# A change to a kernel

A Trainium2 kernel in raw Bass. Each change is traced through the code before it is run; then its result is given, and at the end why.

## The inputs

From the reference program:

~~~python
D_MODEL = 2048
BATCH = 1
SEQ = 256
DEPTH = 1
ATT_HEAD_DIM = 128
ATT_HEADS_PER_GROUP = 8
DILATION_GROUPS = ((128, 1), (512, 4), (2048, 16))
N_ATT_GROUPS = len(DILATION_GROUPS)
ATT_GROUP_WIDTH = ATT_HEADS_PER_GROUP * ATT_HEAD_DIM
ROPE_DIM = ATT_HEAD_DIM // 4
ROPE_THETA = 500000.0
ATT_BLOCK = 128
RET_HEADS = 8
RET_QK_DIM = D_MODEL // 16
RET_V_DIM = 2 * RET_QK_DIM
RET_CHUNK = 128
RET_ROT_BASE = 10000.0
N_EXPERT_GROUPS = 4
EXPERTS_PER_GROUP = 8
N_EXPERTS = N_EXPERT_GROUPS * EXPERTS_PER_GROUP
TOP_K = 2
EXPERT_HIDDEN = D_MODEL // 4
MOE_BLOCK = 128
ALPHA = (2.0 * DEPTH) ** 0.25
BETA = (8.0 * DEPTH) ** -0.25
LN_EPS = 1e-5
NEG_INF = -1e30
IN_SPLITS = (N_ATT_GROUPS * ATT_GROUP_WIDTH,) * 3 + (RET_HEADS * RET_QK_DIM,) * 2 + (RET_HEADS * RET_V_DIM,) * 2 + (D_MODEL,) * 2
IN_WIDTH = sum(IN_SPLITS)
kernel_name = "hybrid_dilated_attn_retention_hmoe_deepnorm"
_drawn_inputs = setup_inputs
def setup_inputs(seed: int = 0) -> dict:
    key = jax.random.key(seed)
    ks = jax.random.split(key, 17)
    f32 = jnp.float32
    L, D = DEPTH, D_MODEL
    nrm = lambda k, shape, scale: jax.random.normal(k, shape, f32) * scale
    return {
        "x": nrm(ks[0], (BATCH, SEQ, D), 1.0),
        "positions": jnp.broadcast_to(jnp.arange(SEQ, dtype=jnp.int32), (BATCH, SEQ)),
        "w_in": nrm(ks[1], (L, D, IN_WIDTH), D ** -0.5),
        "w_branch_attn": nrm(ks[2], (L, ATT_GROUP_WIDTH, D), ATT_GROUP_WIDTH ** -0.5),
        "w_branch_ret": nrm(ks[3], (L, RET_HEADS * RET_V_DIM, D), (RET_HEADS * RET_V_DIM) ** -0.5),
        "w_out": nrm(ks[4], (L, D, D), BETA * D ** -0.5),
        "ln1_scale": 1.0 + nrm(ks[5], (L, D), 0.02),
        "ln1_bias": nrm(ks[6], (L, D), 0.02),
        "w_group_router": nrm(ks[7], (L, D, N_EXPERT_GROUPS), D ** -0.5),
        "b_group_router": nrm(ks[8], (L, N_EXPERT_GROUPS), 0.01),
        "w_expert_router": nrm(ks[9], (L, N_EXPERT_GROUPS, D, EXPERTS_PER_GROUP), D ** -0.5),
        "b_expert_router": nrm(ks[10], (L, N_EXPERT_GROUPS, EXPERTS_PER_GROUP), 0.01),
        "w_expert_gate": nrm(ks[11], (L, N_EXPERTS, D, EXPERT_HIDDEN), D ** -0.5),
        "w_expert_up": nrm(ks[12], (L, N_EXPERTS, D, EXPERT_HIDDEN), D ** -0.5),
        "w_expert_down": nrm(ks[13], (L, N_EXPERTS, EXPERT_HIDDEN, D), BETA * EXPERT_HIDDEN ** -0.5),
        "ln2_scale": 1.0 + nrm(ks[14], (L, D), 0.02),
        "ln2_bias": nrm(ks[15], (L, D), 0.02),
    }
def setup_inputs(seed=0):
    import zlib
    import numpy as np
    out = dict(_drawn_inputs(seed))
    spreads = {}
    factors = {'b_group_router': 18.636, 'b_expert_router': 8.0, 'ln2_scale': 7.768, 'ln2_bias': 7.664}
    for name, (base, spread) in spreads.items():
        noise = np.random.default_rng([zlib.crc32(name.encode()), seed]).standard_normal(out[name].shape)
        drawn = base * np.exp(spread * noise) if base else spread * noise
        out[name] = __import__('jax').numpy.asarray(drawn.astype(out[name].dtype))
    for name, factor in factors.items():
        out[name] = (out[name] * factor).astype(out[name].dtype)
    return out
~~~

## The kernel

This version passes the check below. Parts that the changes do not touch are left out, as marked.

~~~python
import math
from contextlib import ExitStack
import numpy as np
import concourse.bass as bass
from concourse import mybir
F32 = mybir.dt.float32
F32R = mybir.dt.float32r
I32 = mybir.dt.int32
U32 = mybir.dt.uint32
ALU = mybir.AluOpType
ACT = mybir.ActivationFunctionType
AX_X = mybir.AxisListType.X
P = 128
SEQ = 256
TOK = SEQ // P
D = 2048
KD = D // P
CH = 512
# ... lines 19 to 28 left out
NE, NGRP, EPG = 32, 4, 8
HID = 512
# ... lines 31 to 69 left out
ATT_AT = [65, 86, 98, 110]
RET_AT = [121 + 6 * h for h in range(HH)]
EARLY_ROTS = [c for c in ROTS if CHUNKS[c][0] in ("qa", "ka")]
TURNS = sorted([(READ[c] + 3 + (0 if c in EARLY_ROTS else 3 * t), "chunk", c, t) for c in ROTS for t in range(TOK)]
               + [(ATT_AT[h] + 13, "head", h, 0) for h in range(HH)])
NT = len(TURNS)
BR_TILES = (AW + RW) // P // KT
BR = 4 * BR_TILES
OUT = 4 * TPC
T2 = 2 * TILES
T3 = T2 + BR
T4 = T3 + OUT
NA = AW // P // KT
def branch_tile(n):
    j, i = divmod(n, BR_TILES)
    if j < 3:
        return (j, True, i) if i < NA else (j, False, i - NA)
    return (j, False, i) if i < BR_TILES - NA else (j, True, i - BR_TILES + NA)
A_END = [BR_TILES * j + NA - 1 for j in range(3)] + [BR - 1]
R_END_AT = [BR_TILES * (j + 1) - 1 for j in range(3)] + [BR - 1 - NA]
M_PAIRS = {-1: 0, 0: 1, 1: 2, 2: 3, 3: 4, 4: 5, 7: 6, 8: 7}
M_READ = {6: 0, 7: 1}
def out_pair(j):
    return 2 * ((j + 1) % 2)
def ret_bank(j):
    return 6 if j == 3 else 2
KQ = 8
UNITS = 6
GU = 4
KB2 = KH // (UNITS - GU)
QS = KD // KQ
X_BANKS = 6
X_AFTER = ((0,), (1,), (2, 3), (4, 5), (6, 7))
ANGLES_AT, TRIG_AT, TABLES_AT = (4, 5, 6), 7, 8
PAIRS = 4
def place(kind, e):
    return 3 * e + (-1, 0, 4)[kind]
ORDER = sorted((place(kind, e), kind, e) for e in range(2 * PAIRS) for kind in range(3))
def loads_until(kind, k, parts):
    at = place(kind, k)
    return sum(1 for p, kd, _ in ORDER if p <= at and p % PAIRS == at % PAIRS and kd in parts)
LAST_PLACES = {(2, NE - 3): 3, (2, NE - 2): 0, (0, NE - 1): 1, (1, NE - 1): 2, (2, NE - 1): 3}
LAST_PAIR = LAST_PLACES[2, NE - 1]
MORE_PAIRS = (1, 2, 3)
ALL_LOADS = [[sum(1 for e in range(NE) for kind in range(3)
                  if LAST_PLACES.get((kind, e), place(kind, e) % PAIRS) == q
                  and (c == 0 or kind < 2 or e >= NE - 3)) for c in range(2)] for q in range(PAIRS)]
EARLY = {14: (2, 0, 0), 30: (0, 0, 0)}
ROUTER_AT = (3, 4, 5, 6, 7, 8, 9)
WR_LOADS = 1 + NGRP + 2 * 2 + 2
Z_TURN = {11: 0, 18: 1, 26: 2}
Z_COPY = {n + 2: j for n, j in Z_TURN.items()}
# ... lines 122 to 127 stand in the diff
C_INV = C_ID + P
NI = ROT_A + ROT_R
C_FIRST = C_INV + NI
C_TRI = C_FIRST
C_QS = C_TRI + P
C_KS = C_QS + 2 * TOK * HH
C_MASK = C_KS + 2 * TOK * HH
C_END = C_MASK + KEYS
R_IOTA = 0
R_U = R_IOTA + ASSIGN
R_ONE = R_U + P
R_E = R_ONE + P
R_P = R_E + NE
R_ROW = R_P + 1
R_ID = R_ROW + 1
R_END = R_ID + P
def constants():
    t = np.arange(P)
    first = np.zeros((P, C_END), np.float32)
    col = C_MASK
    for tile in range(TOK):
        q = tile * P + t[:, None]
        k = np.arange((tile + 1) * P)[None, :]
        for window, dilation in GROUPS:
            ok = (k <= q) & (q - k <= window) & ((q - k) % dilation == 0)
            first[:, col:col + k.size] = np.where(ok, 0.0, NEG)
            col += k.size
    first[:, C_ID:C_ID + P] = np.eye(P)
    first[:, C_TRI:C_TRI + P] = t[:, None] <= t[None, :]
    inv_a = 500000.0 ** (-np.arange(0, 2 * ROT_A, 2) / (2 * ROT_A))
    inv_r = 10000.0 ** (-np.linspace(0.0, 1.0, ROT_R))
    first[:, C_INV:C_INV + NI] = np.concatenate([inv_a, inv_r])
    gamma = 1.0 - 2.0 ** (-5.0 - np.arange(HEADS))
    n = (np.arange(TOK)[None, :] * P + t[:, None]).astype(np.float64)
    for half in range(2):
        for tile in range(TOK):
            for h in range(HH):
                at = (half * TOK + tile) * HH + h
                g = gamma[half * HH + h]
                first[:, C_QS + at] = g ** n[:, tile]
                first[:, C_KS + at] = g ** -n[:, tile] * DH ** -0.5
    route = np.zeros((P, R_END), np.float32)
    route[:, R_IOTA:R_IOTA + ASSIGN] = np.arange(ASSIGN)
    route[:, R_U:R_U + P] = t[:, None] < t[None, :]
    route[:, R_ONE:R_ONE + P] = 1.0
    route[:, R_E:R_E + NE] = np.arange(NE)
    route[:, R_P] = t
    route[:, R_ROW] = t % ROWS
    route[:, R_ID:R_ID + P] = np.eye(P)
    return first, route
def build(nc, x, positions, w_in, w_branch_attn, w_branch_ret, w_out, ln1_scale, ln1_bias,
          w_group_router, b_group_router, w_expert_router, b_expert_router, w_expert_gate,
# ... lines 180 to 244 left out
    ZACC = at("ZACC", 0, [TOK, D])
    WT0 = [at(f"WT0_{c}", kb, [8 * CH]) for c, kb in enumerate((0, 24))]
    RC = at("RC", 196, [R_END])
# ... lines 248 to 323 left out
    GS = at("GS", 31, [SEQ], F32R)
# ... lines 325 to 331 left out
    WROW = at("WROW", 200.4, [1])
# ... lines 333 to 336 left out
    LN2_AT = slice(ROWS, ROWS + QD)
    GS29 = at("GS29", 196.25, [SEQ], F32R)
    GS30 = at("GS30", 197.25, [SEQ], F32R)
    W29 = at("W29", 200.44, [1])
# ... lines 341 to 400 left out
    y_act, y_dve, g_ready, spread, added = (sem("y_act"), sem("y_dve"), sem("g_ready"),
                                            sem("spread"), sem("added"))
# ... lines 403 to 407 left out
    half_weight, slots_ready, slots_summed, idx_ready = (
        sem("half_weight"), sem("slots_ready"), sem("slots_summed"), sem("idx_ready"))
# ... lines 410 to 462 left out
    GU_BANK, HT_BANK, Y_BANK, XE_BANK, SPREAD = 0, 1, 2, 3, 4
# ... lines 464 to 473 left out
    def _(sp):
        def load_x(q):
            if q == 0:
                for part, done in ((0, x_first), (1, x_landed[0])):
                    cols = slice(part * SEQ, (part + 1) * SEQ)
                    sp.dma_start(XN[:, :, cols], x_rows[:, :, cols]).then_inc(done, 16)
# ... lines 480 to 552 left out
        for n in range(OUT):
# ... lines 554 to 561 left out
            if n == 11:
                sp.wait_ge(m_turned, 8)
                sp.dma_start(RC[:], route_consts).then_inc(rc_landed, 16)
# ... lines 565 to 569 left out
        def load_apart(c, j0, j1):
            cols = slice(j0 * HID, j1 * HID)
            sp.dma_start(WT0[c][:, cols], (gate_w, up_w)[c][:, 0, 1, cols]).then_inc(t_landed[c], 16)
# ... lines 573 to 590 left out
        for part in range(4):
            if part < 3:
                sp.wait_ge(gu_part, part + 1)
            else:
                sp.wait_ge(gu_used, GU + 2)
            at_p = slice(2 * part * HID, (2 * part + 2) * HID)
            if part < 3:
                sp.dma_start(W[q][:, 0, at_p], gate_w[:, 1, 1, (2 * part + 2) * HID:(2 * part + 4) * HID]).then_inc(
                    (part_landed, part_landed, w_landed[q][0])[part], 16)
            sp.dma_start(W[q][:, 1, at_p], up_w[:, 1, 1, at_p]).then_inc(
                w_landed[q][1] if part == 3 else part_landed, 16)
# ... lines 602 to 635 left out
        for part in range(2):
            for c in range(2):
                cols = slice(part * 4 * HID, (part + 1) * 4 * HID)
                sp.dma_start(W[q][:, c, cols], (gate_w, up_w)[c][:, NE - 1, 1, cols]).then_inc(
                    (w_landed[q][c], late_landed[c])[part], 16)
# ... lines 641 to 645 left out
        def store_rows(run):
            for n in range(2):
                cols = slice(n * 2 * CH, (n + 1) * 2 * CH)
                sp.wait_ge(normed, 4 * run + 2 * n + 2)
                sp.dma_start(out_rows[:, :, cols], OB[:, :, cols]).then_inc(stored, 16)
# ... lines 651 to 669 left out
    def _(pe):
# ... lines 671 to 673 left out
        def keep_busy(bank, count, left, right):
            for _ in range(count):
                pe.matmul(PS[:, bank], left, right, start=True, stop=True)
        pe.wait_ge(warm_ready, 1)
        keep_busy(0, 3, SM[:, 0:P], SM[:, P:P + CH])
# ... lines 679 to 693 left out
        keep_busy(0, 1, SM[:, 0:P], SM[:, P:P + CH])
# ... lines 695 to 830 left out
        rid = RC[:, R_ID:R_ID + P]
        NR = NGRP + NE
        def turn_z(j, t):
            for b in range(4):
                mm = pe.transpose(PS[:, (7 if b < 2 else 3) if j == 3 and t else 6 + t, b * P:(b + 1) * P],
                                  Z[:, t, j * CH:(j + 1) * CH].rearrange("p (c b) -> p b c", b=4)[:, b], rid)
# ... lines 837 to 850 left out
        for n in range(OUT):
# ... lines 852 to 880 left out
            if n == CC_AT:
                pe.wait_ge(zt_read, TOK)
                pe.matmul(PS[:, 6, 0:2 * NR], RC[:, R_ONE:R_ONE + P], RCC[:].rearrange("p m n -> p (m n)"),
# ... lines 884 to 886 left out
        upper, ones = RC[:, R_U:R_U + P], RC[:, R_ONE:R_ONE + P]
# ... lines 888 to 892 left out
        keep_busy(2, FILL, rid, RC[:, R_IOTA:R_IOTA + CH])
# ... lines 894 to 905 left out
            pe.matmul(PS[:, 7, PNS:PNS + NE], ones, AC[:, 1], start=False, stop=True).then_inc(counted, 1)
        def gather(item):
            pe.wait_ge(sel_ready, item * TOK + TOK)
            if isinstance(item, int) and item < 2:
                pe.wait_ge(z_norm, TOK)
            else:
                pe.wait_ge(xe_stored, item * QS)
            sel, bank = (SEL1 if isinstance(item, int) and item == 1 else SEL), xe_bank(item)
            for t in range(TOK):
                channels = ZN[:, t].rearrange("p (j c h k) -> p j h c k", j=QS, h=QD // QS, k=KQ * QS // QD)
                for m in range(QD):
                    mm = pe.matmul(PS[m * ROWS:(m + 1) * ROWS, bank].rearrange("p (c k) -> p c k", c=P),
                                   sel[:, t], channels[:, m // 2, m % 2], start=t == 0, stop=t == TOK - 1)
            mm.then_inc(gathered, 1)
        def turn_rows(item):
            pe.wait_ge(xg_stored, item + 1)
            for k in range(KD // QD):
                mm = pe.transpose(PS[:, xe_bank(item), k * P:(k + 1) * P],
                                  xg(item)[:].rearrange("p (c k) -> p k c", c=P)[:, k], rid)
            mm.then_inc(xe_turned, 1)
        def gate_up(item, k4, q, rows, more=False, gathered_between=None, last=False):
            by_place = isinstance(item, int) and item < 2 and q == 0
            if not by_place:
                pe.wait_ge(xe_stored, item * QS + (q + 1))
            pair_q = MORE_PAIRS[q] if more else LAST_PLACES[q, item] if last else place(q, k4) % PAIRS
            apart = isinstance(item, int) and item == 0 and q == 1
            if isinstance(item, int) and item == 1 and q == 1:
                pe.wait_ge(part_landed, 16 * 6)
            for m in range(2):
                if apart:
                    pe.wait_ge(t_landed[m], 16 * 3)
                elif more:
                    pe.wait_ge(w_landed[pair_q][m], item * 16 + 16 * (ALL_LOADS[pair_q][m] + 1 - NE))
                elif last:
                    pe.wait_ge(w_landed[pair_q][m], 16 * ALL_LOADS[pair_q][m])
                elif m == 0:
                    pe.wait_ge(w_landed[pair_q][0], item * 12 + (16 * loads_until(q, k4, (0, 1, 2)) - 12 * k4))
                else:
                    pe.wait_ge(w_landed[pair_q][1], item * 8 + (16 * loads_until(q, k4, (0, 1)) - 8 * k4))
            for j in range(KQ):
                k = KQ * q + j
                odd = j % 2
                if by_place and j < KQ - 1:
                    pe.wait_ge(xe_first, item * (KQ - 1) + j + 1)
                elif by_place:
                    pe.wait_ge(xe_stored, item * QS + 1)
                for m in range(2):
                    c0 = (2 * odd + m) * ROWS
                    w, at_j = WT0[m] if apart else W[pair_q][:, m], j
                    if isinstance(item, int) and item == 1 and q == 1 and m == 0:
                        w, at_j = (W11, j) if j < 2 else (w, j - 2)
# ... lines 957 to 962 stand in the diff
                    mm.then_inc(gu_part, 1)
                    if j == 3:
                        gather(gathered_between)
                    elif j == 5:
                        turn_rows(gathered_between)
            mm.then_inc(gu_used, 2)
        def turn_hidden(item):
            if isinstance(item, int):
                pe.wait_ge(h_ready, item + 1)
            for b in range(KH):
                mm = pe.transpose(PS[:, HT_BANK, b * ROWS:(b + 1) * ROWS],
                                  HB[0:ROWS].rearrange("p (c b) -> p b c", b=KH)[:, b],
                                  RC[0:ROWS, R_ID:R_ID + ROWS])
            mm.then_inc(h_turned, 1)
        def turn_hidden_more(item):
            pe.wait_ge(h_ready, item + 1)
            for b in range(KH):
                mm = pe.matmul(PS[:, HT_BANK, b * ROWS:(b + 1) * ROWS],
                               HB[0:ROWS].rearrange("p (c b) -> p b c", b=KH)[:, b],
                               RC[0:ROWS, R_ID:R_ID + ROWS], start=True, stop=True)
            mm.then_inc(h_turned, 1)
        def down(item, k4, blocks, first=False, halves=False, more=False):
            pair_q = MORE_PAIRS[2] if more else LAST_PLACES[2, item] if halves else place(2, k4) % PAIRS
            for b in blocks:
                if b == 0:
                    pe.wait_ge(ht_ready, item + 1)
                    if not first:
                        pe.wait_ge(y_dve, item)
                if halves:
                    if b % KB2 == 0:
                        pe.wait_ge(w_landed[pair_q][b // KB2],
                                   16 * (ALL_LOADS[pair_q][b // KB2] - (1 if pair_q == LAST_PAIR else 0)))
                elif b == 0 and more:
                    pe.wait_ge(w_landed[pair_q][0], item * 16 + 16 * (ALL_LOADS[pair_q][0] + 1 - NE))
                elif b == 0:
                    pe.wait_ge(w_landed[pair_q][0], item * 12 + (16 * loads_until(2, k4, (0, 1, 2)) - 12 * k4))
                if first and b == KB2:
                    pe.wait_ge(w_landed[pair_q][1], 16)
                for m in range(QD):
                    col = (b % KB2) * D + m * QC
                    mm = pe.matmul(PS[m * ROWS:(m + 1) * ROWS, Y_BANK], HT[:, b],
                                   W[pair_q][:, b // KB2, col:col + QC], start=b == 0, stop=b == KH - 1)
                if b % KB2 == KB2 - 1:
                    mm.then_inc(d_used, 1)
        def down_last():
            item = NE - 1
            pe.wait_ge(ht_ready, item + 1)
            for b in range(KH):
                u = b // KB2
                if b == 0:
                    pe.wait_ge(w_landed[LAST_PAIR][0], 16 * ALL_LOADS[LAST_PAIR][0])
                elif b == KB2:
                    pe.wait_ge(w_landed[LAST_PAIR][1], 16 * ALL_LOADS[LAST_PAIR][1])
                elif b == KH - 1:
                    pe.wait_ge(last_landed, 16)
                for m in range(QD):
                    col = (b % KB2) * D + m * QC
                    mm = pe.matmul(PS[m * ROWS:(m + 1) * ROWS, XE_BANK], HT[:, b],
                                   W[LAST_PAIR][:, u, col:col + QC], start=False, stop=b == KH - 1)
            mm.then_inc(last_summed, 1)
        def down_again():
            pe.wait_ge(again, 1)
            for b in range(KH):
                for m in range(QD):
                    col = (b % KB2) * D + m * QC
                    mm = pe.matmul(PS[m * ROWS:(m + 1) * ROWS, Y_BANK], HT[:, b],
                                   W[LAST_PAIR][:, b // KB2, col:col + QC], start=b == 0, stop=b == KH - 1)
                if b % KB2 == KB2 - 1:
                    mm.then_inc(d_used, 1)
        def gather_sums():
            pe.wait_ge(xe_stored, NE * QS)
            pe.wait_ge(added, (NE - 1) * 4 + 2)
            for t in range(TOK):
                for m in range(QD):
                    pe.matmul(PS[m * ROWS:(m + 1) * ROWS, XE_BANK], SEL[:, t],
                              ZACC[:, t, m * QC:(m + 1) * QC], start=t == 0, stop=False)
        def number_slots():
            pe.wait_ge(slots_ready, 1)
            for m in range(QD):
                for t in range(TOK):
                    mm = pe.matmul(PS[m * ROWS:(m + 1) * ROWS, Y_BANK, 0:1], SEL[:, t], TOKV[:, t:t + 1],
                                   start=t == 0, stop=t == TOK - 1)
            mm.then_inc(slots_summed, 1)
        def join_stats():
# ... lines 1047 to 1061 stand in the diff
                    if part == 1 and m % 2:
                        mm.then_inc(spread, 1)
        def take(item):
            return XE[:, item % 2]
        def spread_norm(j):
            if j == 1:
                pe.wait_ge(table_ready, 1)
            if j < 2:
                pe.wait_ge(s1_landed, 32)
            else:
                pe.wait_ge(based, j - 1)
            for v in range(2):
                for r in range(QD):
                    row = v * KD + j * QD + r
                    mm = pe.matmul(PS[:, norm_bank(j) + v, r * P:(r + 1) * P],
                                   RC[0:2 * KD, R_ID + row:R_ID + row + 1].broadcast_to((2 * KD, P)), LN1R[0:2 * KD],
                                   start=True, stop=True)
            mm.then_inc(s1_spread, 1)
# ... lines 1080 to 1086 stand in the diff
                pe.matmul(PS[:, norm_bank(j) + v], ROW1[LN2_AT, j], LN2H[LN2_AT, v], start=True, stop=False,
                          tile_position=(ROWS, 0))
                mm = pe.matmul(PS[:, norm_bank(j) + v], ROW1[LN2_AT, j], LN2L[LN2_AT, v], start=False, stop=True,
                               tile_position=(ROWS, 0))
            mm.then_inc(s2_spread, 1)
        def spread_compact():
            pe.wait_ge(normed, 3)
            each = ROW1[LN2_AT].rearrange("p j c -> p (j c)")[:, 0:QD * P:QD]
            for v in range(2):
                pe.matmul(PS[:, SPREAD + v], each, LN2H[LN2_AT, v], start=True, stop=False,
                          tile_position=(ROWS, 0))
                mm = pe.matmul(PS[:, SPREAD + v], each, LN2L[LN2_AT, v], start=False, stop=True,
                               tile_position=(ROWS, 0))
            mm.then_inc(s2_spread, 1)
        gather(0)
        place_rows()
        turn_rows(0)
        count_rows()
        pe.wait_ge(sel_ready, 2 * TOK)
        gate_up(0, 0, 0, take(0), gathered_between=1)
        gate_up(1, 1, 0, take(1))
        gate_up(0, 0, 1, take(0))
        gather(2)
        gate_up(1, 1, 1, take(1))
        turn_hidden(0)
        pe.wait_ge(diag_ready, 1)
        for f in range(2):
            pe.matmul(PS[:, 6 + f], ones, DIAG[:, f].rearrange("p a n -> p (a n)"), start=True,
                      stop=True).then_inc(row_sums, 1)
        turn_rows(2)
        down(0, 0, range(KH), first=True)
        pe.wait_ge(h_ready, 2)
        gate_up(2, 2, 0, take(0))
        turn_hidden(1)
        gather(3)
        gate_up(2, 2, 1, take(0))
        turn_rows(3)
        down(1, 1, range(KH))
        spread_norm(0)
        pe.wait_ge(val_ready, 1)
        pe.wait_ge(row_read, 2)
        pe.matmul(PS[0:1, 6, 0:MORE], VAL[:, 0:1], rid[:, 0:MORE], start=True, stop=True)
        pe.matmul(PS[0:1, 6, MORE:MORE + 1], VAL[:, 1:2], rid[:, 0:1], start=True,
                  stop=True).then_inc(row_done, 1)
        for j in range(1, 4):
            spread_norm(j)
        for t in range(TOK):
            spread_rows(0, t)
        pe.wait_ge(h_ready, 3)
        gate_up(3, 3, 0, take(1))
        turn_hidden(2)
        def ahead(i, k):
            k1, k2, k3 = (k + 1) % PAIRS, (k + 2) % PAIRS, (k + 3) % PAIRS
            spread_rows(i, 0)
            gather(i + 3)
            gate_up(i + 2, k2, 1, take(k % 2))
            turn_rows(i + 3)
            down(i + 1, k1, range(KH))
            spread_rows(i, 1)
            if not isinstance(i, int):
                pe.wait_ge(h_ready, i + 3)
                gate_up(i + 3, k3, 0, take((k + 1) % 2))
                turn_hidden(i + 2)
        with pe.Fori(0, NE // PAIRS - 2) as four:
            for k in range(PAIRS):
                ahead(four * PAIRS + (k + 1), (k + 1) % PAIRS)
        for i in range(NE - 7, NE - 4):
            ahead(i, i % PAIRS)
            pe.wait_ge(h_ready, i + 3)
            gate_up(i + 3, (i + 3) % PAIRS, 0, take((i + 1) % 2))
            turn_hidden(i + 2)
        spread_rows(NE - 4, 0)
        gather(NE - 1)
        gate_up(NE - 2, 2, 1, take(0))
        turn_rows(NE - 1)
        down(NE - 3, 1, (0, 1), halves=True)
        spread_rows(NE - 4, 1)
# ... lines 1164 to 1184 stand in the diff
        n_more = pe.value_load(ITAB[0:1, MORE:MORE + 1], min_val=0, max_val=MORE)
        with pe.If(n_more > 0):
            pe.wait_ge(joined, 1)
            pe.wait_ge(last_done, 1)
            down_again()
            for t in range(TOK):
                spread_rows(NE - 1, t)
            with pe.Fori(0, MORE) as i:
                with pe.If(i < n_more):
                    pe.wait_ge(y_dve, i + NE)
                    gather(i + NE)
                    turn_rows(i + NE)
                    for q in range(QS):
                        gate_up(i + NE, 0, q, take(0), more=True)
                    turn_hidden_more(i + NE)
                    down(i + NE, 0, range(KH), more=True)
                    for t in range(TOK):
                        spread_rows(i + NE, t)
            pe.wait_ge(z_more, 1)
            for j in range(4):
                spread_norm2(j, 1)
    @block.scalar
    def _(act):
        act.sem_inc(tile_used, RING)
        act.sem_inc(sums_read, 1)
        act.sem_inc(turn_read, 1)
        def high_x(b):
            act.wait_ge(x_turned, b + 1)
            act.activation(XH[:, 2 * b:2 * b + 2].rearrange("p k n -> p (k n)"), PS[:, 2 + b % X_BANKS],
                           ACT.Copy).then_inc(x_high, 1)
        def read_chunk(half, c):
            kind, g, _, _ = CHUNKS[c]
            act.wait_ge(tile_used, half * TILES + TPC * (c + 1) + RING)
            src = PS[:, pair(half, c):pair(half, c) + 2]
            if c in NATS:
                before = [d for d in NATS if d < c]
                if before and before[-1] in ROTS:
                    act.wait_ge(turned, half * NT + turn_index("chunk", before[-1], 1) + 1)
                elif before:
                    act.wait_ge(g_used, half * len(GRS) + GRS.index(before[-1]) + 1)
                if kind == "gr":
                    act.activation(TH[:], src, ACT.Tanh, scale=0.5)
                if kind in ("qr", "kr"):
                    c0 = (C_QS if kind == "qr" else C_KS) + half * TOK * HH
                    for t in range(TOK):
                        for h in range(HH):
                            at_s = c0 + t * HH + h
                            last = act.activation(NAT[:, t, h * DH:(h + 1) * DH], PS[:, pair(half, c) + t, h * DH:(h + 1) * DH],
                                                  ACT.Copy, scale=CST[:, at_s:at_s + 1])
                    last.then_inc(nat_ready, 1)
                else:
                    act.activation(NAT[:], src, ACT.Copy).then_inc(nat_ready, 1)
# ... lines 1237 to 1378 left out
        def y_high(item, w=WROW):
# ... lines 1380 to 1383 left out
            act.activation(YH[:], PS[:, Y_BANK], ACT.Copy, scale=w[:, 0:1]).then_inc(y_act, 1)
# ... lines 1385 to 1408 left out
        y_high(NE - 3, W29)
# ... lines 1410 to 1431 left out
    def _(dve):
        dve.memset(SM[:, 0:P + CH], 1.0).then_inc(warm_ready, 1)
        def angles(part):
            if part == 0:
# ... lines 1436 to 1448 left out
            if part == 1:
# ... lines 1450 to 1456 left out
            if part == 2:
# ... lines 1458 to 1602 left out
        def router_weights(m):
# ... lines 1604 to 1608 left out
            elif m <= 4:
                ks = slice(4 * (m - 1), 4 * m)
# ... lines 1611 to 1640 left out
        for n in range(OUT):
# ... lines 1642 to 1645 left out
            if n == CC_AT + LAG:
# ... lines 1647 to 1649 left out
                dve.tensor_scalar(REV[:], RC[:, R_E:R_E + NE], -1.0, float(NE), ALU.mult, ALU.add)
# ... lines 1651 to 1682 left out
        def row(c0, n):
            return RC[:, c0:c0 + n][:, None, :].broadcast_to((P, TOK, n))
# ... lines 1685 to 1724 left out
        for t in range(TOK):
            dve.scalar_tensor_tensor(SEL[:, t], RC[:, R_IOTA:R_IOTA + ROWS], PS[:, 6, 2 * t:2 * t + 1],
                                     AC[:, t, 0:1].broadcast_to((P, ROWS)), ALU.is_equal,
                                     ALU.mult).then_inc(sel_ready, 1)
        for t in range(TOK):
            dve.scalar_tensor_tensor(SEL1[:, t], RC[:, R_IOTA:R_IOTA + ROWS], PS[:, 6, 2 * t + 1:2 * t + 2],
# ... lines 1731 to 1740 left out
        def select(at):
            for t in range(TOK):
                dve.tensor_scalar(SELF[:, t], RC[:, R_IOTA:R_IOTA + ROWS], at[:, 0, t:t + 1], None, ALU.is_equal)
            dve.drain()
            for t in range(TOK):
                dve.scalar_tensor_tensor(SEL[:, t], RC[:, R_IOTA:R_IOTA + ROWS], at[:, 1, t:t + 1],
# ... lines 1747 to 1775 left out
        dve.tensor_tensor(OVER[:], NS[:, :, None].broadcast_to((P, NE, steps)),
                          RC[:, R_IOTA + ROWS:R_IOTA + SEQ:ROWS][:, None, :].broadcast_to((P, NE, steps)), ALU.is_gt)
# ... lines 1778 to 1785 left out
        dve.tensor_tensor(PA[:], PA[:], RC[:, R_E:R_E + NE], ALU.subtract)
# ... lines 1787 to 1807 left out
        ident = RC[:, R_ID:R_ID + P]
# ... lines 1809 to 1813 left out
        pidx = RC[:, R_P:R_P + 1]
# ... lines 1815 to 1819 left out
        dve.tensor_tensor(PB[:], PA[:], RC[:, R_E:R_E + NE], ALU.mult)
# ... lines 1821 to 1824 left out
        def hidden(item):
            dve.wait_ge(odd_copied, item + 1)
            dve.tensor_tensor(GSUM_H[0:ROWS], PS[0:ROWS, gu_bank(item)], GB[0:ROWS], ALU.add)
            dve.tensor_tensor(USUM_H[0:ROWS], PS[ROWS:2 * ROWS, gu_bank(item)], UB[0:ROWS],
                              ALU.add).then_inc(h_summed, 1)
            dve.wait_ge(tanh_done, item + 1)
            dve.scalar_tensor_tensor(SG[0:ROWS], TG[0:ROWS], 1.0, GSUM_H[0:ROWS], ALU.add, ALU.mult)
            dve.drain()
            dve.scalar_tensor_tensor(HB[0:ROWS], SG[0:ROWS], 0.5, USUM_H[0:ROWS], ALU.mult,
                                     ALU.mult).then_inc(h_ready, 1)
        def hidden_last():
            item = NE - 1
            dve.wait_ge(gate_copied, 1)
            dve.tensor_tensor(GSUM_H[0:ROWS], PS[0:ROWS, gu_bank(item)], GB[0:ROWS],
                              ALU.add).then_inc(tanh_ready, 1)
            dve.wait_ge(odd_copied, item + 1)
            dve.tensor_tensor(USUM_H[0:ROWS], PS[ROWS:2 * ROWS, gu_bank(item)], UB[0:ROWS],
                              ALU.add).then_inc(h_summed, 1)
            dve.wait_ge(tanh_done, item + 1)
            dve.scalar_tensor_tensor(SG[0:ROWS], TG[0:ROWS], 1.0, GSUM_H[0:ROWS], ALU.add, ALU.mult)
            dve.drain()
            dve.scalar_tensor_tensor(HB[0:ROWS], SG[0:ROWS], WHALF[0:ROWS, 0:1], USUM_H[0:ROWS], ALU.mult,
                                     ALU.mult).then_inc(h_ready, 1)
        def row_weights(item, wrow=WROW):
            dve.drain()
            dve.tensor_scalar(PBASE[:], PBASE[:], float(ROWS), None, ALU.add)
            dve.drain()
            dve.tensor_scalar(HIT[:].rearrange("p n t -> p (n t)"), YPR[:], PBASE[:, 0:1], None, ALU.is_equal)
            dve.drain()
            dve.tensor_tensor(HITW[:].rearrange("p n t -> p (n t)"), HIT[:].rearrange("p n t -> p (n t)"),
                              WTR[:], ALU.mult)
            dve.drain()
            dve.tensor_reduce(wrow[:], HITW[:].rearrange("p n t -> p (n t)"), AX_X, ALU.add).then_inc(w_ready, 1)
        def row_tokens(item, gs=GS):
            dve.drain()
            dve.tensor_tensor(gs[:], HIT[:, 0], HIT[:, 1], ALU.add).then_inc(g_ready, 1)
        def y_low(item, w=WROW):
            dve.wait_ge(y_act, item + 1)
            dve.scalar_tensor_tensor(YL[:], PS[:, Y_BANK], w[:, 0:1], YH[:].bitcast(F32),
                                     ALU.mult, ALU.subtract).then_inc(y_dve, 1)
        def add_rows(item, t):
            for n in range(2):
                dve.wait_ge(spread, item * 4 + (2 * t + n + 1))
                z = ZACC[:, t, n * 2 * QC:(n + 1) * 2 * QC].rearrange("p (m c) -> p m c", m=2)
                dve.tensor_tensor(z, PS[:, SPREAD + 2 * n:SPREAD + 2 * n + 2], z, ALU.add).then_inc(added, 1)
        def row_stats():
            dve.drain()
            for t in range(TOK):
                for j in range(4):
                    dve.bn_stats(BS2[:, t, j], ZACC[:, t, j * CH:(j + 1) * CH])
            dve.drain()
            for t in range(TOK):
# ... lines 1877 to 1894 stand in the diff
            for t in range(TOK):
                dve.scalar_tensor_tensor(ZACC[:, t, cols], ZN[:, t, cols], ALPHA, PS[:, norm_bank(j)], ALU.mult, ALU.mult)
            dve.drain()
            for t in range(TOK):
                last = dve.scalar_tensor_tensor(ZACC[:, t, cols], PS[:, norm_bank(j) + 1], ALPHA, ZACC[:, t, cols],
                                                ALU.mult, ALU.add)
            last.then_inc(based, 1)
        hidden(0)
        select_next(3)
        hidden(1)
        for f, rows in enumerate((YPR, WTR)):
            dve.wait_ge(row_sums, f + 1)
            dve.tensor_copy(rows[:], PS[:, 6 + f]).then_inc(row_read, 1)
        dve.tensor_scalar(PBASE[:], RC[:, R_ROW:R_ROW + 1], float(-ROWS), None, ALU.add)
        row_weights(0)
        row_tokens(0)
        y_low(0)
        select_next(4)
        hidden(2)
        dve.wait_ge(row_done, 1)
        dve.tensor_copy(ITAB[0:1, 0:MORE + 1], PS[0:1, 6, 0:MORE + 1]).then_inc(table_ready, 1)
        for j in range(4):
            norm_base(j)
        dve.drain()
        dve.sem_inc(added, 2)
        for t in range(TOK):
            add_rows(0, t)
        row_weights(1)
        row_tokens(1)
        with dve.Fori(1, NE - 4) as i:
            y_low(i)
            add_rows(i, 0)
            select_next(i + 4)
            hidden(i + 2)
            row_weights(i + 1)
            add_rows(i, 1)
            row_tokens(i + 1)
        row_weights(NE - 3, W29)
# ... lines 1933 to 1948 stand in the diff
                                     float(QD * (t * P - SEQ * QD)), ALU.mult, ALU.add)
        last.then_inc(slots_ready, 1)
        dve.tensor_tensor(SLOT[:], RC[:, R_P:R_P + 1], RC[:, R_ROW:R_ROW + 1], ALU.subtract)
        for m in range(QD):
            dve.tensor_scalar(JOIN[:, m * ROWS:(m + 1) * ROWS], RC[:, R_IOTA:R_IOTA + ROWS], RC[:, R_ROW:R_ROW + 1],
                              None, ALU.is_equal)
        dve.drain()
        for m in range(QD):
# ... lines 1957 to 1975 stand in the diff
        dve.drain()
        dve.tensor_tensor(BSX[:], BS3[:, None, :].broadcast_to((P, QD, 6)), OWN[:], ALU.mult).then_inc(part_stats, 1)
        dve.wait_ge(joined, 1)
        dve.bn_aggr(MV3[:], PS[:, Y_BANK, 8:8 + 6 * QD])
        dve.drain()
        dve.tensor_scalar(VE3[:], MV3[:, 1:2], LN_EPS, None, ALU.add).then_inc(last_var, 1)
        dve.wait_ge(lnc_ready, 1)
        dve.scalar_tensor_tensor(LZ[:], PS[:, XE_BANK], MV3[:, 0:1], LNC[:, 0], ALU.subtract, ALU.mult)
        dve.wait_ge(last_rstd, 1)
        dve.drain()
        dve.scalar_tensor_tensor(LZ[:], LZ[:], RSTD3[:, 0:1], LNC[:, 1], ALU.mult, ALU.add).then_inc(last_done, 1)
        with dve.If(n_more > 0):
            row_tokens(NE - 1)
            dve.memset(WROW[:], 1.0)
            dve.drain()
            dve.sem_inc(again, 1)
            y_low(NE - 1)
            for t in range(TOK):
                add_rows(NE - 1, t)
            with dve.Fori(0, MORE) as i:
                with dve.If(i < n_more):
                    select_next(i + NE)
                    hidden(i + NE)
                    row_weights(i + NE)
                    row_tokens(i + NE)
                    y_low(i + NE)
                    for t in range(TOK):
                        add_rows(i + NE, t)
            dve.drain()
            dve.sem_inc(z_more, 1)
            row_stats()
            dve.wait_ge(stored, 16 * TOK)
            for j in range(4):
                norm_rows(j, 1)
    @block.gpsimd
    def _(pool):
        pool.memset(EPS[:], LN_EPS)
        pool.drain()
        def rstd(var, tmp, dst, half_neg, wait, value, done):
            pool.wait_ge(wait, value)
            pool.tensor_tensor(tmp, var, EPS[:, 0:tmp.shape[1]], ALU.add)
            pool.drain()
            pool.tensor_tensor(dst, tmp, half_neg, ALU.pow).then_inc(done, 1)
        for half in range(2):
            for h in range(HH):
                rstd(MV[:, :, 1], VE[:], RSTD[:], HALFN[:], r_stats, half * HH + h + 1, r_rstd)
        pool.wait_ge(ln_stats, 1)
        pool.tensor_tensor(RSTD1[:], VE1[:], NHF[:], ALU.pow).then_inc(ln_rstd, 1)
        pool.wait_ge(table_ready, 1)
        n_more = pool.value_load(ITAB[0:1, MORE:MORE + 1], min_val=0, max_val=MORE)
        rstd(MV2[:, :, 1], VE2[:], RSTD2[:], NHF[:], d_stats, 1, c_rstd)
        pool.wait_ge(last_var, 1)
        pool.tensor_tensor(RSTD3[:], VE3[:], NHF[:, 0:1], ALU.pow).then_inc(last_rstd, 1)
        pool.wait_ge(idx_ready, 1)
# ... lines 2030 to 2055 left out
~~~

## The check

Each version is built for the chip and then run in the instruction-level simulator with its race detector on. The run must end, and the outputs must be finite and agree with the reference within bounds. A version can fail by a data race, a semaphore race, a deadlock, NaN or inf, wrong values, a read of memory that it has not written, or a refusal by the build. The simulator fills memory that was never written with NaN and refuses most reads of bytes that still belong to an earlier tile.

## Change 1, to the kernel above

~~~diff
--- before.py
+++ after.py
@@ -122,6 +122,7 @@
 Z_LOGIT = {n + 4: j for n, j in Z_TURN.items()}
 CC_AT = 16
 FILL = 5
+LAST_FILL = 2
 LATE = {12: (0, 0, 1), 15: (2, 0, 1), 18: (0, 1, 0), 21: (0, 1, 1)}
 KEYS = NG * P + NG * SEQ
 C_ID = 0
@@ -957,6 +958,7 @@
                     mm = pe.matmul(PS[c0:c0 + ROWS, gu_bank(item)], rows[:, k, 0:ROWS],
                                    w[:, at_j * HID:(at_j + 1) * HID], start=k < 2, stop=k >= KD - 2)
                 if last and q == 1 and j == 3:
+                    spread_norm2(2)
                     for m in range(2):
                         pe.wait_ge(late_landed[m], 16)
                 if gathered_between is not None and j % 2 and j < KQ - 1:
@@ -1047,15 +1049,18 @@
             pe.wait_ge(part_stats, 1)
             pe.matmul(PS[:, Y_BANK, 8:8 + 6 * QD], JOIN[:], BSX[:].rearrange("p j s -> p (j s)"),
                       start=True, stop=True).then_inc(joined, 1)
-        def spread_rows(item, t, gs=GS):
+        def spread_rows(item, t, gs=GS, by_pairs=False):
             if t == 0:
                 pe.wait_ge(g_ready, item + 1)
                 pe.wait_ge(y_act, item + 1)
-            pe.wait_ge(added, item * 4 + 2 * t + 2)
+            if not by_pairs:
+                pe.wait_ge(added, item * 4 + 2 * t + 2)
             for part, y in ((0, YH), (1, YL)):
                 if t == 0 and part == 1:
                     pe.wait_ge(y_dve, item + 1)
                 for m in range(QD):
+                    if by_pairs and part == 0 and m % 2 == 0:
+                        pe.wait_ge(added, item * 4 + 2 * t + 1 + m // 2)
                     rows = slice(m * ROWS, (m + 1) * ROWS)
                     mm = pe.matmul(PS[:, SPREAD + m], gs[rows, t * P:(t + 1) * P], y[rows, :],
                                    start=part == 0, stop=part == 1)
@@ -1080,7 +1085,8 @@
         def spread_norm2(j, run=0):
             if j == 0:
                 pe.wait_ge(ln2_low, 1)
-                pe.wait_ge(added, ((NE - 1) * 4 + 2) if run == 0 else (NE * 4 + 2))
+            if j < 2:
+                pe.wait_ge(added, (NE - 1 + run) * 4 + 1 + j)
             if j >= 2:
                 pe.wait_ge(normed, 4 * run + j - 1)
             for v in range(2):
@@ -1164,21 +1170,22 @@
         down(NE - 3, 1, (2, 3), halves=True)
         pe.wait_ge(h_ready, NE - 1)
         turn_hidden(NE - 2)
-        spread_rows(NE - 3, 0, GS29)
+        spread_rows(NE - 3, 0, GS29, by_pairs=True)
         down(NE - 2, 2, (0, 1), halves=True)
-        spread_rows(NE - 3, 1, GS29)
+        spread_rows(NE - 3, 1, GS29, by_pairs=True)
         down(NE - 2, 2, (2, 3), halves=True)
         for t in range(TOK):
-            spread_rows(NE - 2, t, GS30)
+            spread_rows(NE - 2, t, GS30, by_pairs=True)
         number_slots()
         spread_norm2(0)
         spread_norm2(1)
         gate_up(NE - 1, 3, 0, take(1), last=True)
         gather_sums()
-        spread_norm2(2)
         gate_up(NE - 1, 3, 1, take(1), last=True)
         spread_norm2(3)
         spread_compact()
+        pe.wait_ge(idx_ready, 1)
+        keep_busy(Y_BANK, LAST_FILL, rid, RC[:, R_IOTA:R_IOTA + CH])
         turn_hidden(NE - 1)
         down_last()
         join_stats()
@@ -1877,18 +1884,23 @@
                 last = dve.bn_aggr(MV2[:, t], BS2[:, t].rearrange("p j s -> p (j s)"))
             last.then_inc(d_stats, 1)
             dve.drain()
-        def norm_rows(j, run):
+        def centre_rows(j, run):
             cols = slice(j * CH, (j + 1) * CH)
             dve.wait_ge(s2_spread, 5 * run + j + 1)
             for t in range(TOK):
                 dve.scalar_tensor_tensor(OB[:, t, cols], ZACC[:, t, cols], MV2[:, t, 0:1], PS[:, norm_bank(j)],
                                          ALU.subtract, ALU.mult)
+        def scale_rows(j, run):
+            cols = slice(j * CH, (j + 1) * CH)
             dve.wait_ge(c_rstd, run + 1)
             dve.drain()
             for t in range(TOK):
                 last = dve.scalar_tensor_tensor(OB[:, t, cols], OB[:, t, cols], RSTD2[:, t:t + 1],
                                                 PS[:, norm_bank(j) + 1], ALU.mult, ALU.add)
             last.then_inc(normed, 1)
+        def norm_rows(j, run):
+            centre_rows(j, run)
+            scale_rows(j, run)
         def norm_base(j):
             dve.wait_ge(s1_spread, j + 1)
             cols = slice(j * CH, (j + 1) * CH)
@@ -1933,16 +1945,18 @@
         row_tokens(NE - 3, GS29)
         y_low(NE - 4)
         add_rows(NE - 4, 0)
-        hidden(NE - 2)
         row_weights(NE - 2, W30)
         row_tokens(NE - 2, GS30)
         for j in range(QD):
             dve.tensor_copy(ROW1[LN2_AT, j], RC[LN2_AT, R_ID + ROWS + j:R_ID + ROWS + j + 1].broadcast_to((QD, P)))
         dve.wait_ge(ln2_high, 1)
         dve.tensor_tensor(LN2L[LN2_AT], LN2[LN2_AT], LN2H[LN2_AT].bitcast(F32), ALU.subtract).then_inc(ln2_low, 1)
+        hidden(NE - 2)
         add_rows(NE - 4, 1)
         row_weights(NE - 1)
-        dve.drain()
+        y_low(NE - 3, W29)
+        for t in range(TOK):
+            add_rows(NE - 3, t)
         dve.tensor_scalar(WHALF[:], WROW[:], 0.5, None, ALU.mult)
         for t in range(TOK):
             last = dve.tensor_scalar(TOKV[:, t:t + 1], RC[:, R_P:R_P + 1], float(QD),
@@ -1957,19 +1971,18 @@
             dve.tensor_scalar(OWN[:, m], SLOT[:].broadcast_to((P, 6)), float(m * ROWS), None, ALU.is_equal)
         dve.drain()
         dve.tensor_scalar(SLOT[:], SLOT[:], 1.0 / ROWS, float(QD * SEQ * QD), ALU.mult, ALU.add)
-        y_low(NE - 3, W29)
-        for t in range(TOK):
-            add_rows(NE - 3, t)
         y_low(NE - 2, W30)
         for t in range(TOK):
             add_rows(NE - 2, t)
         row_stats()
-        for j in range(3):
-            norm_rows(j, 0)
-        hidden_last()
-        norm_rows(3, 0)
         dve.wait_ge(slots_summed, 1)
         dve.tensor_tensor(IDX[:], PS[:, Y_BANK, 0:1], SLOT[:], ALU.add).then_inc(idx_ready, 1)
+        for j in range(2):
+            norm_rows(j, 0)
+        centre_rows(2, 0)
+        hidden_last()
+        scale_rows(2, 0)
+        norm_rows(3, 0)
         n_more = dve.value_load(ITAB[0:1, MORE:MORE + 1], min_val=0, max_val=MORE)
         dve.wait_ge(last_summed, 1)
         dve.bn_stats(BS3[:], PS[:, XE_BANK])
~~~

### Trace

1. Hunks in order.
- Adds `LAST_FILL = 2`.
- `gate_up`: `spread_norm2(2)` moves inside, at `last and q == 1 and j == 3`; banks `norm_bank(2)`, +1; `normed`, `s2_spread`.
- `spread_rows`: `by_pairs` splits the `added` wait per pair of banks `SPREAD + m`.
- `spread_norm2`: `added` wait is `(NE-1+run)*4 + 1 + j` for j<2.
- PE tail: `by_pairs=True` for items 29, 30; adds `wait_ge(idx_ready, 1)` and `keep_busy` into `Y_BANK`.
- DVE: `norm_rows` split into `centre_rows`, `scale_rows`.
- DVE: `hidden(30)` moves later; a `dve.drain()` after `row_weights(31)` is replaced by `y_low(29)`, `add_rows(29, t)`.
- DVE: `IDX` moves before the norms; `hidden_last` sits between `centre_rows(2)` and `scale_rows(2)`.

2. Counting `added`. It starts with `dve.sem_inc(added, 2)`; each `add_rows(item, t)` adds 1 per n. After (item, t, n) the value is 2 + 4·item + 2t + n + 1. n=0 reads banks 4–5, n=1 banks 6–7. `QD` is 4, from `n * 2 * QC` covering D in two halves.

3. `by_pairs`. Does `spread_rows(29, 0)` overwrite a bank still read? m=0 waits for 29·4+0+1+0 = 117; `add_rows(28, 1)` n=0 gives 2+112+2+1 = 117, freeing banks 4–5. m=2 waits for 118, which is n=1, banks 6–7. For (29,1): 119 and 120, matching `add_rows(29,0)`: 2+116+1 = 119, 120. For (30,1): 123, 124, matching 2+120+1 = 123, 124. Part 1 follows both waits in program order. The `spread` increments are unchanged. Each bank is freed before its write.

4. Other hazards covered by the old `added` wait: `y[rows]` and `gs` are gated by `y_act`, `y_dve`, `g_ready`, which still stand.

5. `spread_norm2`. Run 0: j=0 waits 125 = `add_rows(30,1)` n=0 (2+120+2+1), freeing banks 4–5 only; j=1 waits 126. This is safe if `norm_bank(0)` is 4 and `norm_bank(1)` is 6. The definition is left out. The printed waits agree with a period of two (`normed >= j-1` for j≥2), and `spread_compact` writes `SPREAD + v` after `normed >= 3`, the release of j=2, which places even j on banks 4–5. That fits j=0 on 4–5.

6. Run 1: j=0 now waits 129, j=1 130, against 130 before; `pe.wait_ge(z_more, 1)` precedes both, after all `add_rows`. Closed by that line.

7. Removed drain. `row_weights(31)` ends with `tensor_reduce(wrow[:], ...)` into `WROW`, `.then_inc(w_ready, 1)`. The reader `dve.tensor_scalar(WHALF[:], WROW[:], 0.5, ...)` previously followed a drain. Now between them stand `y_low(29, W29)` and two `add_rows`, with waits on `y_act >= 30` and `spread >= 117..120`, and no drain. The Trainium skill, "VectorE: DVE Perf Modes", states that a same-engine read-after-write is not made safe by the per-op flush, that a semaphore or one intervening DVE op removed the stale read in measurement, and that the compiler still treats it as needing a semaphore. Five ops intervene here, but an ordering edge has to be sought.

8. Is there a chain from the reduce to the read? `w_ready` after `row_weights(31)` is the 32nd increment. `y_act >= 30` comes from `y_high(NE-3, W29)`, which needs only the increment for item 29; its waits are left out, and nothing printed ties it to item 31. `spread >= 117..120` comes from `spread_rows(29, t)`, gated on `g_ready >= 30`, `y_act`, `y_dve >= 30`, `added`.

9. The `y_dve` link. `y_low(29)` is issued after the reduce on DVE and increments `y_dve` to 30 on its completion. PE waits `y_dve >= 30` before part 1 of `spread_rows(29,0)`, increments `spread` to 117, and DVE waits for 117 before `add_rows`. So `WHALF` is ordered after completion of `y_low(29)`. The Trainium skill, "PSUM — Partial Sum Buffer", gives the VectorE queue as strict FIFO; a later DVE instruction's completion thus follows the reduce's. The loop uses the same inference: `add_rows(..., n=1).then_inc(added)` stands for earlier reads. The round trip orders the reduce before the read of `WROW`.

10. `WROW` overwritten by `row_weights(31)` while ACT reads it in `y_high(28)`? `y_low(28)` waits `y_act >= 29` earlier. `W30` and `W29` are separate. `HIT` reuse starts with `dve.drain()` in `row_weights`.

11. Moving `hidden(30)` later: PE needs `h_ready >= 31` before `turn_hidden(30)`. DVE reaches it after `add_rows(28,0)` and `ln2_high`; `add_rows(28,1)` needs `spread_rows(28,1)`, issued before that PE wait. `ln2_high` lines are left out; the wait previously came after `hidden(30)`, so a cycle exists only if `ln2_high` depends on what `hidden(30)` signals, its `h_summed` or `h_ready >= 31`. On ACT, `hidden(30)`'s `h_summed` feeds `tanh_done`; whether the `ln2_high` producer stands behind that tanh on ACT is not printed.

12. `slots_ready` now follows `add_rows(29,1)`. PE waits for it in `number_slots`, after `spread_rows(30, t)`, which need `y_dve >= 31` and `added` up to 124, all later on DVE and independent of `number_slots`. No cycle.

13. `IDX` early: needs `slots_summed`, needing only `slots_ready`. `number_slots` writes `Y_BANK` after `y_dve >= 31` was waited. `SLOT` is written earlier, with the drain in `row_stats` between. Closed.

14. `spread_norm2(2)` in the middle of `gate_up(31, q=1)`: waits `normed >= 1`, from `scale_rows(0)`, needing `s2_spread >= 1` and `c_rstd`, neither dependent on item 31. It writes banks 4–5, not `gu_bank`; its `mm` is local. `s2_spread` order stays 0,1,2,3, compact. `spread_norm2(3)` needs `normed >= 2`. `spread_compact` needs `normed >= 3` from `scale_rows(2)`, after `hidden_last`, which needs `gate_up(31, 1)` done, already issued, and ACT's `tanh_done`; the old order had `hidden_last` after `normed = 3`. ACT's `lnc_ready` copy waits on the compact spread; its place relative to `tanh_done` is left out, and `norm_rows(3,0)` after `hidden_last` shows nothing against it.

15. `centre_rows(2)` writes `OB`; `scale_rows(2)` drains before reading it. Banks 4–5 are held until `normed = 3`.

16. `keep_busy(Y_BANK, ...)`: output `PS[:, 2]`, `rid` [128,128], moving 512 columns, one bank, as in the existing `keep_busy(2, FILL, ...)`. The last reader of bank 2 is the `IDX` add, completion signalled by `idx_ready`, which PE waits for. `join_stats` later writes columns 8–31 with `start=True`, matmuls completing in order, and only those columns are read after `joined` until `down_again` writes the bank. `down_again` starts with `start=b == 0`. The open accumulation in `XE_BANK` is bank 3, untouched by the clear of bank 2's bits.

17. Weighing. No printed line gives a cycle, wrong count or unwritten read. The riskiest new access is the read of `WROW` for `WHALF` without its drain; it is closed by `dve.wait_ge(spread, ...)` in `add_rows(29, 0)`, reached through `y_dve >= 30`. Lesser risks are `ln2_high` and `norm_bank`, both unprinted. The forecast is a pass, with a data race on `WROW` the likeliest alternative.

Verdict before the run: it passes the check (chance of passing: 66 in 100).

### Result

The version read memory that it had not written, or went out of bounds.

~~~text
RuntimeError: Attempt to read data for sbuf tensor RC_112 (id: 70) accessed memory that's potentially conflicting with
  - GS29_196 (line 185, 
~~~

## Trying a fix

The message, cut after "(line 185, ", says that a read through RC_112 touched bytes now belonging to GS29_196. RC starts at 196 KB and GS29 at 196.25 KB, so the 256 words of GS29 cover RC columns 64 to 319. GS30, at 197.25 KB, covers 320 to 575. The DVE writes both through row_tokens before the last expert's fill, and the change's keep_busy(Y_BANK, LAST_FILL, rid, RC[:, R_IOTA:R_IOTA + CH]) then reads columns 0 to 511. The older fill ran before those writes. To keep the filler at its width, a repair can supply 512 written, still live columns of the dtype of rid. RC from R_ONE on holds only 290. ZN stays live for gather(i + NE), and norm_base reads it without a bitcast, so likely F32. The other printed late RC reads stay below column 32 or from R_P upward.

~~~diff
--- before.py
+++ after.py
@@ -1186,5 +1186,5 @@
         spread_compact()
         pe.wait_ge(idx_ready, 1)
-        keep_busy(Y_BANK, LAST_FILL, rid, RC[:, R_IOTA:R_IOTA + CH])
+        keep_busy(Y_BANK, LAST_FILL, rid, ZN[:, 0, 0:CH])
         turn_hidden(NE - 1)
         down_last()
~~~

The fill reads rid, outside GS29 and GS30 and still needed by turn_rows(i + NE), and ZN, which PE has read since z_norm. Both operands are 128 partitions, and the moving one keeps 512 columns, so no count or space changes. The product is never used. Risks are a dtype of ZN unlike that of rid, as its declaration is left out, and a hidden fault behind this one, such as the WROW read without its drain. A pass is likelier. Chance of passing: 80 in 100.

The patched version passed the check.

The run confirms that the stale moving operand was the only fault the check found; the patched version was not run on a chip. The patch removes that read, but the filler's product is used in neither version, so the outputs are the same and what it changes is that the check is quiet. It adds no wait: the filler keeps its place and 512 columns, and no part of the change is given up. That `ZN` has the dtype of `rid` was inferred from other uses, since its declaration is left out, and the build accepted the pair. The dropped drain before `WHALF` was not tested alone.

## Why change 1 failed

The rule comes from the check: in most reads, a matmul's moving operand like this one among them, bytes last written under another tensor's name may not be read through the earlier one. What protected `RC[:, R_IOTA:R_IOTA + CH]` before the change was its place: its printed use as filler, `keep_busy(2, FILL, ...)`, is issued before `gather(0)`, and the DVE reaches its writes to `GS29` and `GS30` only after waits on later PE work, such as those on `spread`. The wait on `idx_ready` gives the new read no such shelter: it places the read after both `row_tokens` writes. Only the checker objects to that read, since `join_stats` and `down_again` overwrite the filler's product with `start`. Chip: not run.

The trace in hindsight. Step 16 went wrong: "`rid` [128,128], moving 512 columns, one bank, as in the existing `keep_busy(2, FILL, ...)`". It checked the shapes and the output bank, and assumed that an operand valid early in the kernel was still `RC` at the end. The printed addresses of `RC`, `GS29` and `GS30` show that only the first 64 columns of the read survive. Step 17's "No printed line gives a cycle, wrong count or unwritten read" is therefore false.

The `added` and `spread` counts in steps 2–9 recount correctly. The risk ranked first, `WROW` read without its drain, stands unchanged in the patched version, so the checker accepts it; the chip was not run. Step 9 drew completion order from "strict FIFO", which that page states of the queue only.

To carry over. Where buffers are placed by hand at overlapping addresses and an existing read is copied to a later point, even as filler, convert its slice to bytes. Then check which overlapping tensor wrote that range last before the new point.
